# A change to a kernel

A Trainium2 kernel in Tile. Each change is traced through the code before it is run; then its result is given, and at the end why.

## The inputs

From the reference program:

~~~python
D_MODEL = 2048
BATCH = 1
SEQ = 512
DEPTH = 1
DEC_BATCH = 8
DEC_SEQ = 4
PAST_LEN = 4096
PAGE_SIZE = 128
MIX_WIDTH = D_MODEL
ATTN_WIDTH = MIX_WIDTH // 2
POOL_WIDTH = MIX_WIDTH - ATTN_WIDTH
HEAD_DIM = 64
N_HEADS_A = ATTN_WIDTH // HEAD_DIM
DILATED_CONFIGS = ((128, 1), (512, 4), (2048, 16))
MAX_WINDOW = max(w for w, _ in DILATED_CONFIGS)
BLOCK = 128
POOL_WINDOWS = (2, 4, 8, 16)
N_POOL_GROUPS = len(POOL_WINDOWS)
POOL_GROUP_DIM = POOL_WIDTH // N_POOL_GROUPS
POOL_STATE = max(POOL_WINDOWS) - 1
NUM_BUCKETS = 32
MAX_DISTANCE = MAX_WINDOW
D_FF = -(-8 * D_MODEL // (3 * 256)) * 256
IN_COLS = 3 * ATTN_WIDTH + POOL_WIDTH
EPS = 1e-6
kernel_name = "hymba_dilated_pool_decoder_step"
_drawn_inputs = setup_inputs
def setup_inputs(seed: int = 0) -> dict:
    key = jax.random.key(seed)
    ks = jax.random.split(key, 16)
    win_cache = min(MAX_WINDOW, PAST_LEN)
    nrm = jax.random.normal
    f32 = jnp.float32
    return {
        "x_prompt": nrm(ks[0], (BATCH, SEQ, D_MODEL), f32),
        "x_sample": nrm(ks[1], (DEC_BATCH, DEC_SEQ, D_MODEL), f32),
        "cache_k": nrm(ks[2], (DEPTH, DEC_BATCH, win_cache, N_HEADS_A, HEAD_DIM), f32),
        "cache_v": nrm(ks[3], (DEPTH, DEC_BATCH, win_cache, N_HEADS_A, HEAD_DIM), f32),
        "state_pool": nrm(ks[4], (DEPTH, DEC_BATCH, POOL_STATE, POOL_WIDTH), f32),
        "rel_bias": 0.5 * nrm(ks[5], (NUM_BUCKETS, N_HEADS_A), f32),
        "norm_mix": 1.0 + 0.05 * nrm(ks[6], (DEPTH, D_MODEL), f32),
        "w_in": nrm(ks[7], (DEPTH, D_MODEL, IN_COLS), f32) * D_MODEL ** -0.5,
        "w_pool": nrm(ks[8], (DEPTH, N_POOL_GROUPS, POOL_GROUP_DIM, POOL_GROUP_DIM), f32) * POOL_GROUP_DIM ** -0.5,
        "pool_scale": 1.0 + 0.05 * nrm(ks[9], (DEPTH, POOL_WIDTH), f32),
        "w_out": nrm(ks[10], (DEPTH, MIX_WIDTH, D_MODEL), f32) * MIX_WIDTH ** -0.5,
        "norm_ffn": 1.0 + 0.05 * nrm(ks[11], (DEPTH, D_MODEL), f32),
        "w_gate": nrm(ks[12], (DEPTH, D_MODEL, D_FF), f32) * D_MODEL ** -0.5,
        "w_up": nrm(ks[13], (DEPTH, D_MODEL, D_FF), f32) * D_MODEL ** -0.5,
        "w_down": nrm(ks[14], (DEPTH, D_FF, D_MODEL), f32) * D_FF ** -0.5,
        "norm_final": 1.0 + 0.05 * nrm(ks[15], (D_MODEL,), f32),
    }
def setup_inputs(seed=0):
    import zlib
    import numpy as np
    out = dict(_drawn_inputs(seed))
    spreads = {}
    factors = {}
    for name, (base, spread) in spreads.items():
        noise = np.random.default_rng([zlib.crc32(name.encode()), seed]).standard_normal(out[name].shape)
        drawn = base * np.exp(spread * noise) if base else spread * noise
        out[name] = __import__('jax').numpy.asarray(drawn.astype(out[name].dtype))
    for name, factor in factors.items():
        out[name] = (out[name] * factor).astype(out[name].dtype)
    return out
~~~

## The kernel

This version passes the check below.

~~~python
import math
from collections import deque
from contextlib import ExitStack
import numpy as np
import concourse.bass as bass
import concourse.tile as tile
from concourse import mybir
F32 = mybir.dt.float32
F32R = mybir.dt.float32r
AF = mybir.ActivationFunctionType
ALU = mybir.AluOpType
AX = mybir.AxisListType
PSUM = bass.MemoryType.PSUM
DRAM = bass.MemoryType.DRAM
P = 128
DM = 2048
KT = DM // P
SEQ = 512
DB, DT = 8, 4
NS = DB * DT
TOK = SEQ + NS
HALF = TOK // 2
H, DH = 16, 64
FF = 5632
NFF = FF // P
NB = 32
WC = 2048
EPS = 1e-6
NEG = -1.0e30
CONFIGS = ((128, 1), (512, 4), (2048, 16))
POOL_W = (2, 4, 8, 16)
PST = 15
KEYS = [i for i in range(WC - 512) if i % 16 < DT] + list(range(WC - 512, WC))
NK = len(KEYS)
NJ = NK // P
NL = NK + NS
HL = NL // 2
NK1 = HL - NS
PIECE = 2048
U_ORDER = [6, 7, 4, 5, 2, 3, 0, 1]
CHUNK = 8
def bucket(d):
    if d < NB // 2:
        return max(d, 0)
    v = np.log(np.float32(d) / np.float32(NB // 2)) / np.float32(math.log(WC / (NB // 2))) * np.float32(NB // 2)
    return min(NB // 2 + int(v), NB - 1)
def mult(d):
    return sum(1 for w, s in CONFIGS if 0 <= d <= w and d % s == 0)
def split12(x):
    m, e = np.frexp(np.float64(x))
    hi = np.ldexp(np.round(m * 4096) / 4096, e)
    return np.float32(hi), np.float32(np.float64(x) - hi)
def constants():
    c = {}
    c33 = np.zeros((NB + 1, 640), np.float32)
    for x in range(640):
        d = 511 - x
        n = mult(d)
        if n:
            c33[bucket(d), x] = 1.0
            c33[NB, x] = math.log(n)
        else:
            c33[NB, x] = NEG
    c["c33"] = c33
    boh = np.zeros((P, NL), np.float32)
    brow = np.zeros((16, NL), np.float32)
    for k in range(NL):
        for t in range(DT):
            d = WC + t - KEYS[k] if k < NK else t - (k - NK) % DT
            n = mult(d)
            if n:
                boh[t * NB + bucket(d), k] = 1.0
                brow[t, k], brow[4 + t, k] = split12(math.log(n))
            else:
                brow[t, k] = NEG
        if k >= NK:
            for b in range(DB):
                if b != (k - NK) // DT:
                    brow[8 + b, k] = NEG
    c["boh"], c["brow"] = boh, brow
    r = np.arange(P)
    rh, rb, rl, rt = r // 64, r // 8 % 8, r // 4 % 2, r % 4
    sel = np.zeros((16, P), np.float32)
    for t in range(DT):
        sel[t] = sel[4 + t] = rt == t
    for b in range(DB):
        sel[8 + b] = rb == b
    c["sel"] = sel
    c["delta"] = (r[:, None] // NB == np.arange(DT)[None]).astype(np.float32)
    vm = (rb[:, None, None] % 4 == np.arange(4)[None, :, None]) & (rl[:, None, None] == np.arange(P)[None, None] // 64)
    c["vmask"] = vm.astype(np.float32)
    c["sel64"] = ((rh * 32 + rb * 4 + rt)[:, None] == np.arange(64)[None]).astype(np.float32)
    c["rcnt"] = np.ascontiguousarray(np.broadcast_to(1.0 / np.arange(1, 17, dtype=np.float32), (P, 16)))
    c["ident"] = np.eye(P, dtype=np.float32)
    return c
class Stream:
    def __init__(self, nc, pool, units, width, ahead_dma, ahead_prep, held):
        self.nc, self.pool, self.units, self.width = nc, pool, units, width
        self.ahead_dma, self.ahead_prep, self.held = ahead_dma, ahead_prep, held
        self.nd = self.np = self.nu = 0
        self.raw, self.parts = {}, {}
    def load(self, upto):
        while self.nd < min(len(self.units), upto):
            ap = self.units[self.nd]
            t = self.pool.tile([P, self.width, P], F32, tag="raw", name="raw", bufs=self.ahead_dma)
            self.nc.sync.dma_start(t[:, :ap.shape[1]], ap)
            self.raw[self.nd] = (t, ap.shape[1])
            self.nd += 1
    def prep(self, upto):
        nc = self.nc
        bufs = self.ahead_prep + self.held
        while self.np < min(len(self.units), upto):
            self.load(self.np + 1)
            t, n = self.raw.pop(self.np)
            hi = self.pool.tile([P, self.width, P], F32R, tag="whi", name="whi", bufs=bufs)
            lo = self.pool.tile([P, self.width, P], F32R, tag="wlo", name="wlo", bufs=bufs)
            nc.scalar.activation(hi[:, :n], t[:, :n], AF.Copy)
            nc.vector.tensor_sub(lo[:, :n], t[:, :n], hi[:, :n].bitcast(F32))
            self.parts[self.np] = (hi, lo, n)
            self.np += 1
    def next(self):
        self.prep(self.nu + 1 + self.ahead_prep)
        self.load(self.np + self.ahead_dma)
        r = self.parts.pop(self.nu)
        self.nu += 1
        return r
def program(ctx, tc, a):
    nc = tc.nc
    ctx.enter_context(tc.manual_schedule())
    def pool(name, side="left", **k):
        return tc.tile_pool(name=name, bufs=1, side=side, **k)
    cst = ctx.enter_context(pool("cst"))
    dr = ctx.enter_context(tc.tile_pool(name="dr", bufs=1, space=DRAM))
    pacc = ctx.enter_context(tc.tile_pool(name="pacc", bufs=1, space=PSUM))
    dma = nc.sync.dma_start
    gains = cst.tile([P, 3, KT], F32, name="gains")
    nc.scalar.dma_start(gains, a["gains"])
    ones = cst.tile([P, P], F32, name="ones")
    nc.gpsimd.memset(ones, 1.0 / DM)
    mixd = [dr.tile([P, TOK], F32, name=f"mixd{i}") for i in range(KT)]
    x1d = [dr.tile([P, TOK], F32, name=f"x1d{i}") for i in range(KT)]
    def two(t):
        return t.rearrange("p (a b) -> p a b", a=2)
    def acc_tile():
        return pacc.tile([P, 2, 512], F32, tag="acc", name="acc", bufs=2)
    def mm3(acc, wh, wl, xh, xl, i, kt, start, stop):
        for h in range(2):
            c = slice(h * HALF, (h + 1) * HALF)
            o = acc[:, h, :HALF]
            nc.tensor.matmul(o, wh[:, i, :], xh[:, kt, c], start=start, stop=False)
            nc.tensor.matmul(o, wh[:, i, :], xl[:, kt, c], start=False, stop=False)
            nc.tensor.matmul(o, wl[:, i, :], xh[:, kt, c], start=False, stop=stop)
    def inv_rms(pool, ssum, acc, out):
        for h in range(2):
            nc.tensor.matmul(acc[:, h, :HALF], ones, ssum[:, h * HALF:(h + 1) * HALF], start=True, stop=True)
        v = pool.tile([P, TOK], F32, name="rv", tag="rv")
        s = pool.tile([P, TOK], F32, name="rs", tag="rs")
        nc.vector.tensor_scalar(two(v), acc[:, :, :HALF], EPS, None, op0=ALU.add)
        nc.scalar.activation(s, v, AF.Sqrt)
        nc.vector.reciprocal(out, s)
        nc.vector.tensor_mul(s, out, out)
        nc.vector.tensor_mul(s, s, v)
        nc.vector.tensor_scalar(s, s, -0.5, 1.5, op0=ALU.mult, op1=ALU.add)
        nc.vector.tensor_mul(out, out, s)
    UW = 4
    NU = KT // UW
    u_order = U_ORDER
    order = []
    for hp in range(8):
        order += [hp, 8 + hp, 16 + hp]
    order += [24 + ft for ft in u_order]
    col = lambda w, nt, u: w[nt][:, UW * u:UW * u + UW, :]
    units = []
    for u in range(NU):
        units += [col(a["w_in"], nt, u) for nt in order[:2]]
    for nt in order[2:]:
        units += [col(a["w_in"], nt, u) for u in range(NU)]
    for nt in range(KT):
        units += [col(a["w_out"], nt, u) for u in range(NU)]
    chunks = [(c, min(CHUNK, NFF - c)) for c in range(0, NFF, CHUNK)]
    for c, n in chunks:
        for f in range(c, c + n):
            for w in ("w_gate", "w_up"):
                units += [col(a[w], f, u) for u in range(NU)]
        for nt in range(KT):
            units += [a["w_down"][nt][:, k:k + UW, :] for k in range(c, c + n, UW)]
    pa = ExitStack()
    wpa = ctx.enter_context(pool("wpa"))
    ws = Stream(nc, wpa, units, UW, 5, 2, 2)
    hp_ = pa.enter_context(pool("hp"))
    hH = hp_.tile([P, KT, TOK], F32R, name="hH")
    hL = hp_.tile([P, KT, TOK], F32R, name="hL")
    rinv = hp_.tile([P, TOK], F32, name="rinv")
    ep = ctx.enter_context(pool("ep", side="right"))
    psx = ExitStack()
    pS = psx.enter_context(tc.tile_pool(name="pS", bufs=1, space=PSUM))
    accq, acck = acc_tile(), acc_tile()
    with pool("st", side="right") as sp:
        ssum = sp.tile([P, TOK], F32, name="ssum")
        xts = [None] * KT
        def load_x(lo, hi):
            for kt in range(lo, hi):
                xts[kt] = sp.tile([P, TOK], F32, name="xt", tag="xt", bufs=KT)
                dma(xts[kt], a["xT"][kt])
        def norm_step(kt):
            x = xts[kt]
            gcol = gains[:, 0, kt:kt + 1]
            nc.scalar.activation(hH[:, kt, :], x, AF.Copy, scale=gcol)
            nc.vector.scalar_tensor_tensor(hL[:, kt, :], x, gcol, hH[:, kt, :].bitcast(F32), op0=ALU.mult,
                                           op1=ALU.subtract)
        def square_step(kt):
            if kt == 0:
                nc.scalar.activation(ssum, xts[kt], AF.Square)
            else:
                sq = sp.tile([P, TOK], F32, name="sq", tag="sq", bufs=2)
                nc.scalar.activation(sq, xts[kt], AF.Square)
                nc.vector.tensor_add(ssum, ssum, sq)
        load_x(0, 1)
        ws.load(2)
        load_x(1, 4)
        ws.load(4)
        load_x(4, 8)
        ws.load(5)
        load_x(8, KT)
        norm_step(0)
        ws.prep(2)
        norm_step(1)
        for u in range(NU):
            wq, wk = ws.next(), ws.next()
            for i in range(UW):
                kt = UW * u + i
                if kt + 2 < KT:
                    norm_step(kt + 2)
                square_step(kt)
                for acc, w in ((accq, wq), (acck, wk)):
                    mm3(acc, w[0], w[1], hH, hL, i, kt, kt == 0, kt == KT - 1)
        racc = pS.tile([P, 2, 512], F32, tag="samp", name="racc")
        inv_rms(sp, ssum, racc, rinv)
    ra = ExitStack()
    at = ra.enter_context(pool("at", side="right"))
    pieces = []
    for g in range(4):
        for kh in range(2):
            for bl in range(4):
                pieces.append((a["ck0"] if kh == 0 else a["ck1"])[g, bl])
        for j in range(NJ):
            pieces.append(a["cv"][g, j])
    NBUF = 3
    loaded = deque()
    state = {"n": 0}
    ident = at.tile([P, P], F32, name="ident")
    rb33 = at.tile([NB + 1, H], F32, name="rb33")
    rb4 = at.tile([P, H], F32, name="rb4")
    delta = at.tile([P, DT], F32, name="delta")
    bohR = at.tile([P, NL], F32R, name="bohR")
    browR = at.tile([16, NL], F32R, name="browR")
    selR = at.tile([16, P], F32R, name="selR")
    vmask = at.tile([P, 4, P], F32, name="vmask")
    sel64 = at.tile([P, 64], F32, name="sel64")
    btH = at.tile([P, 4, P], F32R, name="btH")
    btL = at.tile([P, 4, P], F32R, name="btL")
    qz = [at.tile([P, 2, 160], F32, name=f"qz{i}") for i in range(4)]
    qd = [at.tile([P, 2, 32], F32, name=f"qd{i}") for i in range(4)]
    kn = [at.tile([P, NS], F32, name=f"kn{i}") for i in range(4)]
    vn = [at.tile([P, P], F32, name=f"vn{i}") for i in range(4)]
    pt7 = at.tile([P, P], F32, name="pt7")
    fd = dr.tile([H, P, 640], F32, name="fd")
    kvp = [None]
    def load_piece():
        n = state["n"]
        if n < len(pieces):
            src = pieces[n]
            t = kvp[0].tile([P, PIECE], F32, tag="kv", name="kv", bufs=NBUF)
            w = src.shape[1] * src.shape[2]
            v = t[:, :w].rearrange("p (c k) -> p c k", c=src.shape[1])
            dma(v, src)
            loaded.append(v)
            state["n"] = n + 1
    def setup_steps():
        for t in qz + qd + vn + [pt7]:
            nc.gpsimd.memset(t, 0.0)
        with pool("tmp", side="right") as tmp:
            nc.gpsimd.memset(rb33, 1.0)
            dma(rb33[:NB], a["rel_bias"])
            c33 = tmp.tile([NB + 1, 640], F32, name="c33")
            dma(c33, a["c33"])
            dma(ident, a["ident"])
            for t in range(DT):
                dma(rb4[t * NB:(t + 1) * NB], a["rel_bias"])
            dma(delta, a["delta"])
            boh = tmp.tile([P, NL], F32, name="boh")
            dma(boh, a["boh"])
            brow = tmp.tile([16, NL], F32, name="brow")
            dma(brow, a["brow"])
            sel = tmp.tile([16, P], F32, name="sel")
            dma(sel, a["sel"])
            dma(vmask, a["vmask"])
            dma(sel64, a["sel64"])
            yield
            f_sb = tmp.tile([H, 640], F32, name="f_sb")
            fps = pS.tile([P, 2, 512], F32, tag="samp", name="fps")
            for i in range(2):
                nc.tensor.matmul(fps[:H, i, :320], rb33, c33[:, 320 * i:320 * i + 320], start=True, stop=True)
            nc.vector.tensor_copy(f_sb.rearrange("p (a b) -> p a b", a=2), fps[:H, :, :320])
            dma(fd, f_sb[:, None, :].to_broadcast([H, P, 640]))
            yield
            rbH = tmp.tile([P, H], F32R, name="rbH")
            rbL = tmp.tile([P, H], F32R, name="rbL")
            nc.scalar.activation(rbH, rb4, AF.Copy)
            nc.vector.tensor_sub(rbL, rb4, rbH.bitcast(F32))
            nc.scalar.activation(bohR, boh, AF.Copy)
            nc.scalar.activation(browR, brow, AF.Copy)
            nc.scalar.activation(selR, sel, AF.Copy)
            yield
            for src, dst in ((rbH, btH), (rbL, btL)):
                for g in range(4):
                    for hpl in range(2):
                        for hl in range(2):
                            h = 4 * g + 2 * hpl + hl
                            o = dst[:, g, hpl * 64:hpl * 64 + 64].rearrange("p (b l t) -> p b l t", b=DB, l=2)[:, :, hl]
                            nc.vector.tensor_scalar(o, delta[:, None, :].to_broadcast([P, DB, DT]),
                                                    src[:, h:h + 1].bitcast(F32), None, op0=ALU.mult)
                    if g % 2:
                        yield
        kvp[0] = ra.enter_context(pool("kvp", side="right"))
        for _ in range(NBUF):
            load_piece()
        yield
    qT, kT, vT, spl = {}, {}, {}, {}
    def q_out(hp, acc):
        qT[hp] = ep.tile([P, TOK], F32, name="qT", tag="tA")
        nc.vector.scalar_tensor_tensor(two(qT[hp]), acc[:, :, :HALF], DH ** -0.5, two(rinv), op0=ALU.mult, op1=ALU.mult)
    def k_out(hp, acc):
        kT[hp] = ep.tile([P, TOK], F32, name="kT", tag="tB")
        nc.vector.tensor_mul(two(kT[hp]), acc[:, :, :HALF], two(rinv))
        dma(a["k"][hp], kT[hp])
    def v_out(hp, acc):
        vT[hp] = at.tile([P, TOK], F32, name="vT", tag="vT", bufs=2)
        nc.vector.tensor_mul(two(vT[hp]), acc[:, :, :HALF], two(rinv))
        dma(a["v"][hp], vT[hp])
    def spread(hp):
        q, k = qT.pop(hp), kT.pop(hp)
        p = hp % 4
        for hl in range(2):
            r = slice(64 * hl, 64 * hl + 64)
            qs = q[r, SEQ:].rearrange("p (h b t) -> p h b t", h=2, b=4)
            z = qz[p][r].rearrange("p h (b c) -> p h b c", b=4)[:, :, :, 4 * hl:4 * hl + 4]
            nc.vector.tensor_copy(z, qs)
            d = qd[p][r].rearrange("p h (b c) -> p h b c", b=4)[:, :, :, 4 * hl:4 * hl + 4]
            nc.vector.tensor_copy(d, qs)
        nc.vector.tensor_copy(kn[p], k[:, SEQ:])
        t = []
        for n, s in (("q", q), ("k", k)):
            hi = at.tile([P, SEQ], F32R, name=n + "h", tag=n + "h")
            lo = at.tile([P, SEQ], F32R, name=n + "l", tag=n + "l")
            nc.scalar.activation(hi, s[:, :SEQ], AF.Copy)
            nc.vector.tensor_sub(lo, s[:, :SEQ], hi.bitcast(F32))
            t += [hi, lo]
        spl[hp] = t
    def prompt_steps(hp):
        qh, ql, kh, kl = spl.pop(hp)
        v = vT.pop(hp)
        th = []
        for s in range(2):
            t = at.tile([P, SEQ], F32, name="th", tag=f"th{s}")
            dma(t, bass.AP(tensor=fd.tensor, offset=fd.offset + (2 * hp + s) * P * 640 + 127, ap=[[639, P], [1, SEQ]]))
            th.append(t)
        pt = pS.tile([P, 4, P], F32, tag="T", name="tps")
        for j in range(4):
            nc.tensor.transpose(pt[:, j], v[:, j * P:(j + 1) * P], ident)
        vtok = at.tile([P, 4, P], F32, name="vtok", tag="vtok")
        nc.vector.tensor_copy(vtok, pt)
        yield
        pt = pS.tile([P, 4, P], F32, tag="T", name="tps")
        nc.tensor.transpose(pt[:NS, 0], v[:, SEQ:], ident)
        nc.vector.tensor_copy(vn[hp % 4][:NS], pt[:NS, 0])
        yield
        ptt = [at.tile([P, 3, SEQ], F32, name="ptt", tag=f"ptt{s}") for s in range(2)]
        probs, sms = {}, {}
        def scores(n):
            i, s = divmod(n, 2)
            w = (i + 1) * P
            r = slice(64 * s, 64 * s + 64)
            c = slice(i * P, (i + 1) * P)
            ps = pS.tile([P, 512], F32, tag="S", name="S")
            o = ps[:, :w]
            nc.tensor.matmul(o, qh[r, c], kh[r, :w], start=True, stop=False)
            nc.tensor.matmul(o, qh[r, c], kl[r, :w], start=False, stop=False)
            nc.tensor.matmul(o, ql[r, c], kh[r, :w], start=False, stop=True)
            prob = at.tile([P, SEQ], F32, name="prob", tag="prob", bufs=3)
            sm = at.tile([P, 4], F32, name="sm", tag="sm", bufs=4)
            nc.vector.tensor_tensor_reduce(prob[:, :w], o, th[s][:, SEQ - w:], 1.0, NEG, op0=ALU.add, op1=ALU.max,
                                           accum_out=sm[:, 0:1])
            nc.vector.tensor_scalar(sm[:, 1:2], sm[:, 0:1], -1.0, None, op0=ALU.mult)
            nc.scalar.activation(prob[:, :w], prob[:, :w], AF.Exp, bias=sm[:, 1:2], accum_out=sm[:, 2:3])
            probs[n], sms[n] = prob, sm
        def scaled(n):
            w = (n // 2 + 1) * P
            sm = sms.pop(n)
            nc.vector.reciprocal(sm[:, 3:4], sm[:, 2:3])
            nc.vector.tensor_scalar(probs[n][:, :w], probs[n][:, :w], sm[:, 3:4], None, op0=ALU.mult)
        def turned(n):
            i, s = divmod(n, 2)
            prob = probs.pop(n)
            pt = pS.tile([P, 4, P], F32, tag="T", name="tps")
            for j in range(i + 1):
                nc.tensor.transpose(pt[:, j], prob[:, j * P:(j + 1) * P], ident)
            m = min(i + 1, 3)
            nc.vector.tensor_copy(ptt[s][:, :m, i * P:(i + 1) * P], pt[:, :m])
            if i == 3:
                nc.scalar.activation(ptt[s][:, 1, :P], pt[:, 3], AF.Copy)
        for n in range(10):
            if n >= 2:
                turned(n - 2)
            if n < 8:
                scores(n)
            if 1 <= n < 9:
                scaled(n - 1)
            yield
        po = pS.tile([P, 512], F32, tag="S", name="O")
        for j in range(4):
            for s in range(2):
                rhs = ptt[s][:, j, j * P:] if j < 3 else ptt[s][:, 1, :P]
                nc.tensor.matmul(po[64 * s:64 * s + 64, j * P:], vtok[:, j, 64 * s:64 * s + 64], rhs,
                                 start=(j == 0), stop=(j == 3), skip_group_check=True)
            if j % 2:
                yield
        m = at.tile([P, SEQ], F32, name="mp", tag="mp")
        nc.vector.tensor_copy(m, po)
        dma(mixd[hp][:, :SEQ], m)
        yield
    def sample_steps(g):
        ps = pS.tile([P, 2, 512], F32, tag="samp", name="SS")
        par = [(2 * g + hpl) % 4 for hpl in range(2)]
        for kh in range(2):
            o = ps[:, kh, :HL]
            ks = slice(kh * HL, (kh + 1) * HL)
            nc.tensor.matmul(o, btH[:, g], bohR[:, ks], start=True, stop=False, skip_group_check=True)
            if kh:
                for c in range(4):
                    nc.tensor.matmul(ps[32 * c:32 * c + 32, 1, NK1:HL], qd[par[c // 2]][:, c % 2],
                                     kn[par[c // 2]], start=False, stop=False, skip_group_check=True)
            for bl in range(4):
                kv = loaded.popleft()
                for c in range(4):
                    nc.tensor.matmul(ps[32 * c:32 * c + 32, kh, :kv.shape[2]],
                                     qz[par[c // 2]][:, c % 2, 32 * bl:32 * bl + 32], kv[:, c],
                                     start=False, stop=False, skip_group_check=True)
                load_piece()
                yield
            nc.tensor.matmul(o, btL[:, g], bohR[:, ks], start=False, stop=False, skip_group_check=True)
            nc.tensor.matmul(o, selR, browR[:, ks], start=False, stop=True, skip_group_check=True)
            yield
        sm = at.tile([P, 4], F32, name="sm", tag="sms", bufs=2)
        prob = at.tile([P, NL], F32, name="sprob", tag="sprob")
        nc.vector.tensor_reduce(sm[:, 0:1], ps[:, :, :HL], axis=AX.XY, op=ALU.max)
        nc.vector.tensor_scalar(sm[:, 1:2], sm[:, 0:1], -1.0, None, op0=ALU.mult)
        nc.scalar.activation(prob.rearrange("p (a b) -> p a b", a=2), ps[:, :, :HL], AF.Exp, bias=sm[:, 1:2],
                             accum_out=sm[:, 2:3])
        yield
        nc.vector.reciprocal(sm[:, 3:4], sm[:, 2:3])
        nc.vector.tensor_scalar(prob, prob, sm[:, 3:4], None, op0=ALU.mult)
        yield
        ptr = at.tile([P, NJ, P], F32, name="ptr", tag="ptr")
        for half in range(2):
            pt = pS.tile([P, 4, P], F32, tag="T", name="tps")
            for jj in range(4):
                j = 4 * half + jj
                if j < NJ:
                    nc.tensor.transpose(pt[:, jj], prob[:, j * P:(j + 1) * P], ident)
                else:
                    nc.tensor.transpose(pt[:NS, jj], prob[:, j * P:], ident)
            if half == 0:
                nc.vector.tensor_copy(ptr[:, :4], pt)
            else:
                nc.vector.tensor_copy(ptr[:, 4:], pt[:, :3])
                nc.vector.tensor_copy(pt7[:NS], pt[:NS, 3])
            yield
        pot = pS.tile([P, 2, 512], F32, tag="samp", name="SO")
        po = pot[:, 0]
        for j in range(NJ + 1):
            kv = loaded.popleft() if j < NJ else None
            for c in range(4):
                l = (ptr[:, j] if j < NJ else pt7)[:, 32 * c:32 * c + 32]
                if j < NJ:
                    r = kv.rearrange("p c (b f) -> p c b f", b=DB)[:, c // 2, 4 * (c % 2):4 * (c % 2) + 4]
                else:
                    r = vn[par[c // 2]][:, None, :].to_broadcast([P, 4, P])
                nc.tensor.matmul(po[32 * c:32 * c + 32, :].rearrange("p (b f) -> p b f", b=4), l, r,
                                 start=(j == 0), stop=(j == NJ), skip_group_check=True)
            if j < NJ:
                load_piece()
            yield
        vm = at.tile([P, 4, P], F32, name="vm", tag="vm")
        nc.vector.tensor_mul(vm, po.rearrange("p (b f) -> p b f", b=4), vmask)
        yield
        for b in range(4):
            nc.tensor.matmul(pot[:, 1, :64], vm[:, b], sel64, start=(b == 0), stop=(b == 3))
        m = at.tile([P, 64], F32, name="ms", tag="ms")
        nc.vector.tensor_copy(m, pot[:, 1, :64])
        for hpl in range(2):
            dma(mixd[2 * g + hpl][:, SEQ:], m[:, 32 * hpl:32 * hpl + 32])
        yield
    zH, zL = {}, {}
    PAD = 16
    psc = ep.tile([P, 8], F32, name="psc")
    rcnt = ep.tile([P, 16], F32, name="rcnt")
    def u_out(ft, acc):
        g, w = ft // 2, POOL_W[ft // 2]
        st = ep.tile([P, DB, PST], F32, name="st", tag="st")
        dma(st, a["state"][:, ft])
        u = ep.tile([P, PAD + TOK], F32, name="u", tag="tA")
        nc.gpsimd.memset(u[:, :PAD], 0.0)
        nc.vector.tensor_mul(two(u[:, PAD:]), acc[:, :, :HALF], two(rinv))
        dma(a["pp"][ft], u[:, PAD + SEQ - PST:PAD + SEQ])
        uc = ep.tile([P, DB, PST + DT], F32, name="uc", tag="uc")
        nc.vector.tensor_copy(uc[:, :, :PST], st)
        nc.vector.tensor_copy(uc[:, :, PST:], u[:, PAD + SEQ:].rearrange("p (b t) -> p b t", b=DB))
        dma(a["sp"][ft], uc[:, :, DT:])
        z = ep.tile([P, TOK], F32, name="z", tag="tB")
        cur, sh, lvl = u, 1, 0
        while sh < w:
            lo = PAD - (w - 2 * sh)
            nxt = ep.tile([P, PAD + SEQ], F32, name="ps", tag=f"ps{lvl % 2}")
            nc.vector.tensor_add(nxt[:, lo:], cur[:, lo:PAD + SEQ], cur[:, lo - sh:PAD + SEQ - sh])
            cur, sh, lvl = nxt, 2 * sh, lvl + 1
        nc.vector.tensor_mul(z[:, :w - 1], cur[:, PAD:PAD + w - 1], rcnt[:, :w - 1])
        nc.vector.tensor_sub(z[:, :w - 1], z[:, :w - 1], u[:, PAD:PAD + w - 1])
        nc.vector.scalar_tensor_tensor(z[:, w - 1:SEQ], cur[:, PAD + w - 1:], 1.0 / w, u[:, PAD + w - 1:PAD + SEQ],
                                       op0=ALU.mult, op1=ALU.subtract)
        cur, sh, lvl = uc, 1, 0
        while sh < w:
            lo = PST - (w - 2 * sh)
            nxt = ep.tile([P, DB, PST + DT], F32, name="ss", tag=f"ss{lvl % 2}")
            nc.vector.tensor_add(nxt[:, :, lo:], cur[:, :, lo:], cur[:, :, lo - sh:PST + DT - sh])
            cur, sh, lvl = nxt, 2 * sh, lvl + 1
        nc.vector.scalar_tensor_tensor(z[:, SEQ:].rearrange("p (b t) -> p b t", b=DB), cur[:, :, PST:], 1.0 / w,
                                       uc[:, :, PST:], op0=ALU.mult, op1=ALU.subtract)
        if ft % 2 == 0:
            zH[g] = ep.tile([P, 2, TOK], F32R, name="zH", tag="zH")
            zL[g] = ep.tile([P, 2, TOK], F32R, name="zL", tag="zL")
        nc.scalar.activation(zH[g][:, ft % 2], z, AF.Copy)
        nc.vector.tensor_sub(zL[g][:, ft % 2], z, zH[g][:, ft % 2].bitcast(F32))
    wpp = {}
    def pool_weights(g):
        raw = ep.tile([P, 2, 256], F32, name="wpr", tag="wpr")
        dma(raw, a["w_pool"][:, g])
        wH = ep.tile([P, 2, 256], F32R, name="wpH", tag="wpH")
        wL = ep.tile([P, 2, 256], F32R, name="wpL", tag="wpL")
        nc.scalar.activation(wH, raw, AF.Copy)
        nc.vector.tensor_sub(wL, raw, wH.bitcast(F32))
        wpp[g] = (wH, wL)
    def pool_out(g, psum, done):
        wH, wL = wpp.pop(g)
        for n in range(2):
            m = ep.tile([P, TOK], F32, name="pm", tag="pm")
            for h in range(2):
                o = psum[0].tile([P, 512], F32, tag="S", name="pout", bufs=psum[1])[:, :HALF]
                c = slice(h * HALF, (h + 1) * HALF)
                f = slice(n * P, (n + 1) * P)
                for i in range(2):
                    nc.tensor.matmul(o, wH[:, i, f], zH[g][:, i, c], start=(i == 0), stop=False)
                    nc.tensor.matmul(o, wH[:, i, f], zL[g][:, i, c], start=False, stop=False)
                    nc.tensor.matmul(o, wL[:, i, f], zH[g][:, i, c], start=False, stop=(i == 1))
                nc.vector.tensor_scalar(m[:, c], o, psc[:, 2 * g + n:2 * g + n + 1], None, op0=ALU.mult)
            done(8 + 2 * g + n, m)
            yield
    def project(acc):
        for u in range(NU):
            wh, wl, _ = ws.next()
            for i in range(UW):
                kt = UW * u + i
                mm3(acc, wh, wl, hH, hL, i, kt, kt == 0, kt == KT - 1)
                yield
    def run(gen, n=10 ** 6):
        for _ in range(n):
            if next(gen, 0) == 0:
                return False
        return True
    SPAN = 3 * KT
    S_FROM, S_TO = 2 * SPAN, 29 * KT
    S_STEPS, P_STEPS = 4 * 27, 16
    clock = {"d": 2 * KT, "s": 0, "p": 0}
    samples = deque()
    prompt = [setup_steps()]
    def tick(lo, hi):
        clock["d"] += 1
        d = clock["d"]
        while prompt and clock["p"] < (d - lo) * P_STEPS / (hi - lo):
            clock["p"] += 1
            if not run(prompt[0], 1):
                prompt.pop()
        while samples and clock["s"] < (d - S_FROM) * S_STEPS / (S_TO - S_FROM):
            clock["s"] += 1
            if not run(samples[0], 1):
                samples.popleft()
    q_out(0, accq)
    k_out(0, acck)
    for hp in range(8):
        for what, out in enumerate((q_out, k_out, v_out)):
            if hp == 0 and what < 2:
                continue
            acc = acc_tile()
            for _ in project(acc):
                tick(SPAN * hp + (2 * KT if hp == 0 else 0), SPAN * hp + SPAN - 2)
            out(hp, acc)
        while prompt:
            if not run(prompt[0]):
                prompt.pop()
        clock["p"] = 0
        spread(hp)
        prompt.append(prompt_steps(hp))
        if hp % 2:
            samples.append(sample_steps(hp // 2))
    dma(psc, a["pool_scale"])
    dma(rcnt, a["rcnt"])
    def finish(queue):
        while queue:
            run(queue.pop())
    def to_dram(kt, m):
        dma(mixd[kt], m)
    def mix_in(kt, t):
        nc.scalar.activation(mH[:, kt], t, AF.Copy)
        nc.vector.tensor_sub(mL[:, kt], t, mH[:, kt].bitcast(F32))
    def mix_load(kt):
        t = mp.tile([P, TOK], F32, name="mst", tag="mst", bufs=2)
        dma(t, mixd[kt])
        mix_in(kt, t)
    pb = ExitStack()
    mixes = deque()
    pools = deque()
    pp = [pS, 1]
    for n, ft in enumerate(u_order):
        if n == 6:
            finish(prompt)
            while samples:
                run(samples.popleft())
            ra.close()
            psx.close()
            mp = pb.enter_context(pool("mp", side="right"))
            mH = mp.tile([P, KT, TOK], F32R, name="mH")
            mL = mp.tile([P, KT, TOK], F32R, name="mL")
            pp[:] = [pb.enter_context(tc.tile_pool(name="pw", bufs=1, space=PSUM)), 2]
            mixes.extend(list(range(8)) + [8 + f for f in u_order[:4]])
        acc = acc_tile()
        for i, _ in enumerate(project(acc)):
            tick(8 * SPAN, 8 * SPAN + 3 * KT)
            if pools and i in (10, 12):
                run(pools[0], 1)
            if mixes and i % 2:
                mix_load(mixes.popleft())
        pools.clear()
        if n % 2 == 0:
            pool_weights(ft // 2)
        u_out(ft, acc)
        if n % 2:
            pools.append(pool_out(ft // 2, pp, to_dram if n < 4 else mix_in))
    pa.close()
    m_order = list(range(8)) + [8 + f for f in u_order]
    hp2 = ctx.enter_context(pool("hp2"))
    h2H = hp2.tile([P, KT, TOK], F32R, name="h2H")
    h2L = hp2.tile([P, KT, TOK], F32R, name="h2L")
    rinv2 = hp2.tile([P, TOK], F32, name="rinv2")
    ssum2 = hp2.tile([P, TOK], F32, name="ssum2")
    xs = {}
    def load_x2(nt):
        xs[nt] = mp.tile([P, TOK], F32, name="xr", tag="xr", bufs=2)
        dma(xs[nt], a["xT"][nt])
    load_x2(0)
    for nt in range(16):
        if nt + 1 < 16:
            load_x2(nt + 1)
        acc = acc_tile()
        for u in range(NU):
            wh, wl, _ = ws.next()
            for i in range(UW):
                j = UW * u + i
                if pools and j in (12, 13):
                    run(pools[0], 1)
                mm3(acc, wh, wl, mH, mL, i, m_order[j], j == 0, j == KT - 1)
        pools.clear()
        x1 = mp.tile([P, TOK], F32, name="x1", tag="x1", bufs=2)
        nc.vector.tensor_add(two(x1), acc[:, :, :HALF], two(xs.pop(nt)))
        gcol = gains[:, 1, nt:nt + 1]
        nc.scalar.activation(h2H[:, nt], x1, AF.Copy, scale=gcol)
        nc.vector.scalar_tensor_tensor(h2L[:, nt], x1, gcol, h2H[:, nt].bitcast(F32), op0=ALU.mult, op1=ALU.subtract)
        dma(x1d[nt], x1)
        if nt == 0:
            nc.scalar.activation(ssum2, x1, AF.Square)
        else:
            sq = mp.tile([P, TOK], F32, name="sq2", tag="sq2", bufs=2)
            nc.scalar.activation(sq, x1, AF.Square)
            nc.vector.tensor_add(ssum2, ssum2, sq)
    pb.close()
    fp = ctx.enter_context(pool("fp"))
    pac2 = ctx.enter_context(tc.tile_pool(name="pac2", bufs=1, space=PSUM))
    x2 = fp.tile([P, KT, TOK], F32, name="x2")
    for nt in range(16):
        dma(x2[:, nt], x1d[nt])
    ssum3 = fp.tile([P, TOK], F32, name="ssum3")
    gH = fp.tile([P, CHUNK, TOK], F32R, name="gH")
    gL = fp.tile([P, CHUNK, TOK], F32R, name="gL")
    flip = [0]
    def acc4():
        flip[0] ^= 1
        if flip[0]:
            return pac2.tile([P, 2, 512], F32, tag="acc2", name="acc2", bufs=2)
        return acc_tile()
    for ci, (c0, n) in enumerate(chunks):
        for f in range(n):
            ag, au = acc4(), acc4()
            for wi, acc in enumerate((ag, au)):
                for u in range(NU):
                    wh, wl, _ = ws.next()
                    for i in range(UW):
                        kt = UW * u + i
                        mm3(acc, wh, wl, h2H, h2L, i, kt, kt == 0, kt == KT - 1)
                if ci == 0 and f == 0 and wi == 0:
                    inv_rms(fp, ssum2, acc4(), rinv2)
            t1 = fp.tile([P, TOK], F32, name="t1", tag="t1")
            t2 = fp.tile([P, TOK], F32, name="t2", tag="t2")
            nc.vector.tensor_mul(two(t1), ag[:, :, :HALF], two(rinv2))
            nc.scalar.activation(t1, t1, AF.Silu)
            nc.vector.tensor_mul(two(t2), au[:, :, :HALF], two(rinv2))
            nc.vector.tensor_mul(t1, t1, t2)
            nc.scalar.activation(gH[:, f], t1, AF.Copy)
            nc.vector.tensor_sub(gL[:, f], t1, gH[:, f].bitcast(F32))
        last = ci == len(chunks) - 1
        for nt in range(16):
            acc = acc4()
            for u in range(n // UW):
                wh, wl, _ = ws.next()
                for i in range(UW):
                    k = UW * u + i
                    mm3(acc, wh, wl, gH, gL, i, k, k == 0, k == n - 1)
            nc.vector.tensor_add(two(x2[:, nt]), acc[:, :, :HALF], two(x2[:, nt]))
            if last:
                if nt == 0:
                    nc.scalar.activation(ssum3, x2[:, nt], AF.Square)
                else:
                    sq = fp.tile([P, TOK], F32, name="t2", tag="t2")
                    nc.scalar.activation(sq, x2[:, nt], AF.Square)
                    nc.vector.tensor_add(ssum3, ssum3, sq)
    racc = acc4()
    inv_rms(fp, ssum3, racc, rinv2)
    for nt in range(16):
        nc.vector.scalar_tensor_tensor(x2[:, nt], x2[:, nt], gains[:, 2, nt:nt + 1], rinv2, op0=ALU.mult,
                                       op1=ALU.mult)
        nc.sync.dma_start(a["y"][nt], x2[:, nt])
def kernel(**inputs):
    import concourse.bacc as bacc
    from concourse.bass_utils import run_bass_kernel_spmd
    i = {k: np.asarray(v) for k, v in inputs.items()}
    con = np.ascontiguousarray
    def tiles(w):
        k, n = w.shape
        return con(w.reshape(k // P, P, n // P, P).transpose(2, 1, 0, 3))
    x = np.concatenate([i["x_prompt"][0], i["x_sample"].reshape(NS, DM)], 0)
    ins = constants()
    ins["xT"] = con(x.T.reshape(KT, P, TOK))
    ins["w_in"] = tiles(i["w_in"][0])
    wo = i["w_out"][0].reshape(KT, P, DM)
    ins["w_out"] = tiles(wo[list(range(8)) + [8 + f for f in U_ORDER]].reshape(DM, DM))
    ins["w_gate"] = tiles(i["w_gate"][0])
    ins["w_up"] = tiles(i["w_up"][0])
    ins["w_down"] = tiles(i["w_down"][0])
    ins["w_pool"] = con(i["w_pool"][0].reshape(4, 2, P, 256).transpose(2, 0, 1, 3))
    ins["pool_scale"] = con(i["pool_scale"][0].reshape(8, P).T)
    g = np.stack([i["norm_mix"][0], i["norm_ffn"][0], i["norm_final"]])
    ins["gains"] = con(g.reshape(3, KT, P).transpose(2, 0, 1))
    ins["rel_bias"] = con(i["rel_bias"])
    ins["state"] = con(i["state_pool"][0].reshape(DB, PST, 8, P).transpose(3, 2, 0, 1))
    ck = i["cache_k"][0][:, KEYS].reshape(2, 4, NK, 4, 2, P)
    ck = ck.transpose(3, 1, 5, 4, 0, 2).reshape(4, 4, P, 4, NK)
    ins["ck0"], ins["ck1"] = con(ck[..., :HL]), con(ck[..., HL:])
    cv = i["cache_v"][0][:, KEYS].reshape(DB, NJ, P, 4, 2, P)
    ins["cv"] = con(cv.transpose(3, 1, 2, 4, 0, 5)).reshape(4, NJ, P, 2, DB * P)
    outs = {"y": (KT, P, TOK), "k": (8, P, TOK), "v": (8, P, TOK), "pp": (8, P, PST), "sp": (8, P, DB, PST)}
    nc = bacc.Bacc("TRN2", target_bir_lowering=False, num_devices=1, dynamic_dma_scratch_size=1024)
    a = {n: nc.dram_tensor(n, v.shape, mybir.dt.from_np(v.dtype), kind="ExternalInput").ap() for n, v in ins.items()}
    for n, s in outs.items():
        a[n] = nc.dram_tensor(n, s, F32, kind="ExternalOutput").ap()
    with tile.TileContext(nc) as tc, ExitStack() as ctx:
        program(ctx, tc, a)
    res = run_bass_kernel_spmd(nc, [ins], core_ids=[0]).results[0]
    y = res["y"].reshape(DM, TOK).T
    k = res["k"].reshape(H * DH, TOK).T
    v = res["v"].reshape(H * DH, TOK).T
    pp = res["pp"].reshape(8 * P, PST).T
    sp = res["sp"].reshape(8 * P, DB, PST).transpose(1, 2, 0)
    return (con(y[:SEQ])[None], con(y[SEQ:]).reshape(DB, DT, DM),
            con(k[:SEQ]).reshape(1, 1, SEQ, H, DH), con(v[:SEQ]).reshape(1, 1, SEQ, H, DH), con(pp)[None, None],
            con(k[SEQ:]).reshape(1, DB, DT, H, DH), con(v[SEQ:]).reshape(1, DB, DT, H, DH), con(sp)[None])
~~~

## The check

Each version is built for the chip and then run in the instruction-level simulator with its race detector on. The run must end, and the outputs must be finite and agree with the reference within bounds. A version can fail by a data race, a semaphore race, a deadlock, NaN or inf, wrong values, a read of memory that it has not written, or a refusal by the build. The simulator fills memory that was never written with NaN and refuses most reads of bytes that still belong to an earlier tile. Tile gives a tile its slot at its first write; tiles of one tag take their slots in the order in which the code first writes them, while other ready work may be reordered; a deadlock over slots is found when the kernel is built.

## Change 1, to the kernel above

~~~diff
--- before.py
+++ after.py
@@ -137,6 +137,7 @@
     nc.scalar.dma_start(gains, a["gains"])
     ones = cst.tile([P, P], F32, name="ones")
     nc.gpsimd.memset(ones, 1.0 / DM)
+    fd = dr.tile([H, P, 640], F32, name="fd")
     mixd = [dr.tile([P, TOK], F32, name=f"mixd{i}") for i in range(KT)]
     x1d = [dr.tile([P, TOK], F32, name=f"x1d{i}") for i in range(KT)]
     def two(t):
@@ -150,12 +151,13 @@
             nc.tensor.matmul(o, wh[:, i, :], xh[:, kt, c], start=start, stop=False)
             nc.tensor.matmul(o, wh[:, i, :], xl[:, kt, c], start=False, stop=False)
             nc.tensor.matmul(o, wl[:, i, :], xh[:, kt, c], start=False, stop=stop)
-    def inv_rms(pool, ssum, acc, out):
-        for h in range(2):
-            nc.tensor.matmul(acc[:, h, :HALF], ones, ssum[:, h * HALF:(h + 1) * HALF], start=True, stop=True)
+    def inv_rms(pool, ssum, banks, out):
         v = pool.tile([P, TOK], F32, name="rv", tag="rv")
         s = pool.tile([P, TOK], F32, name="rs", tag="rs")
-        nc.vector.tensor_scalar(two(v), acc[:, :, :HALF], EPS, None, op0=ALU.add)
+        for h in range(2):
+            c = slice(h * HALF, (h + 1) * HALF)
+            nc.tensor.matmul(banks[h][:, :HALF], ones, ssum[:, c], start=True, stop=True)
+            nc.vector.tensor_scalar(v[:, c], banks[h][:, :HALF], EPS, None, op0=ALU.add)
         nc.scalar.activation(s, v, AF.Sqrt)
         nc.vector.reciprocal(out, s)
         nc.vector.tensor_mul(s, out, out)
@@ -196,6 +198,15 @@
     pS = psx.enter_context(tc.tile_pool(name="pS", bufs=1, space=PSUM))
     accq, acck = acc_tile(), acc_tile()
     with pool("st", side="right") as sp:
+        rb33 = sp.tile([NB + 1, H], F32, name="rb33")
+        nc.gpsimd.memset(rb33, 1.0)
+        nc.scalar.dma_start(rb33[:NB], a["rel_bias"])
+        c33 = sp.tile([NB + 1, 640], F32, name="c33")
+        nc.scalar.dma_start(c33, a["c33"])
+        f_sb = sp.tile([H, 640], F32, name="f_sb")
+        fps = pS.tile([P, 2, 512], F32, tag="samp", name="fps")
+        for i in range(2):
+            nc.tensor.matmul(fps[:H, i, :320], rb33, c33[:, 320 * i:320 * i + 320], start=True, stop=True)
         ssum = sp.tile([P, TOK], F32, name="ssum")
         xts = [None] * KT
         def load_x(lo, hi):
@@ -222,6 +233,8 @@
         load_x(4, 8)
         ws.load(5)
         load_x(8, KT)
+        nc.vector.tensor_copy(f_sb.rearrange("p (a b) -> p a b", a=2), fps[:H, :, :320])
+        dma(fd, f_sb[:, None, :].to_broadcast([H, P, 640]))
         norm_step(0)
         ws.prep(2)
         norm_step(1)
@@ -234,8 +247,7 @@
                 square_step(kt)
                 for acc, w in ((accq, wq), (acck, wk)):
                     mm3(acc, w[0], w[1], hH, hL, i, kt, kt == 0, kt == KT - 1)
-        racc = pS.tile([P, 2, 512], F32, tag="samp", name="racc")
-        inv_rms(sp, ssum, racc, rinv)
+        inv_rms(sp, ssum, [pS.tile([P, 512], F32, tag=t, name="racc") for t in "ST"], rinv)
     ra = ExitStack()
     at = ra.enter_context(pool("at", side="right"))
     pieces = []
@@ -249,7 +261,6 @@
     loaded = deque()
     state = {"n": 0}
     ident = at.tile([P, P], F32, name="ident")
-    rb33 = at.tile([NB + 1, H], F32, name="rb33")
     rb4 = at.tile([P, H], F32, name="rb4")
     delta = at.tile([P, DT], F32, name="delta")
     bohR = at.tile([P, NL], F32R, name="bohR")
@@ -264,7 +275,6 @@
     kn = [at.tile([P, NS], F32, name=f"kn{i}") for i in range(4)]
     vn = [at.tile([P, P], F32, name=f"vn{i}") for i in range(4)]
     pt7 = at.tile([P, P], F32, name="pt7")
-    fd = dr.tile([H, P, 640], F32, name="fd")
     kvp = [None]
     def load_piece():
         n = state["n"]
@@ -280,10 +290,6 @@
         for t in qz + qd + vn + [pt7]:
             nc.gpsimd.memset(t, 0.0)
         with pool("tmp", side="right") as tmp:
-            nc.gpsimd.memset(rb33, 1.0)
-            dma(rb33[:NB], a["rel_bias"])
-            c33 = tmp.tile([NB + 1, 640], F32, name="c33")
-            dma(c33, a["c33"])
             dma(ident, a["ident"])
             for t in range(DT):
                 dma(rb4[t * NB:(t + 1) * NB], a["rel_bias"])
@@ -296,13 +302,6 @@
             dma(sel, a["sel"])
             dma(vmask, a["vmask"])
             dma(sel64, a["sel64"])
-            yield
-            f_sb = tmp.tile([H, 640], F32, name="f_sb")
-            fps = pS.tile([P, 2, 512], F32, tag="samp", name="fps")
-            for i in range(2):
-                nc.tensor.matmul(fps[:H, i, :320], rb33, c33[:, 320 * i:320 * i + 320], start=True, stop=True)
-            nc.vector.tensor_copy(f_sb.rearrange("p (a b) -> p a b", a=2), fps[:H, :, :320])
-            dma(fd, f_sb[:, None, :].to_broadcast([H, P, 640]))
             yield
             rbH = tmp.tile([P, H], F32R, name="rbH")
             rbL = tmp.tile([P, H], F32R, name="rbL")
@@ -447,7 +446,7 @@
                                      qz[par[c // 2]][:, c % 2, 32 * bl:32 * bl + 32], kv[:, c],
                                      start=False, stop=False, skip_group_check=True)
                 load_piece()
-                yield
+                yield 1
             nc.tensor.matmul(o, btL[:, g], bohR[:, ks], start=False, stop=False, skip_group_check=True)
             nc.tensor.matmul(o, selR, browR[:, ks], start=False, stop=True, skip_group_check=True)
             yield
@@ -490,7 +489,7 @@
                                  start=(j == 0), stop=(j == NJ), skip_group_check=True)
             if j < NJ:
                 load_piece()
-            yield
+            yield 1
         vm = at.tile([P, 4, P], F32, name="vm", tag="vm")
         nc.vector.tensor_mul(vm, po.rearrange("p (b f) -> p b f", b=4), vmask)
         yield
@@ -513,10 +512,12 @@
         nc.gpsimd.memset(u[:, :PAD], 0.0)
         nc.vector.tensor_mul(two(u[:, PAD:]), acc[:, :, :HALF], two(rinv))
         dma(a["pp"][ft], u[:, PAD + SEQ - PST:PAD + SEQ])
+        yield
         uc = ep.tile([P, DB, PST + DT], F32, name="uc", tag="uc")
         nc.vector.tensor_copy(uc[:, :, :PST], st)
         nc.vector.tensor_copy(uc[:, :, PST:], u[:, PAD + SEQ:].rearrange("p (b t) -> p b t", b=DB))
         dma(a["sp"][ft], uc[:, :, DT:])
+        yield
         z = ep.tile([P, TOK], F32, name="z", tag="tB")
         cur, sh, lvl = u, 1, 0
         while sh < w:
@@ -524,10 +525,12 @@
             nxt = ep.tile([P, PAD + SEQ], F32, name="ps", tag=f"ps{lvl % 2}")
             nc.vector.tensor_add(nxt[:, lo:], cur[:, lo:PAD + SEQ], cur[:, lo - sh:PAD + SEQ - sh])
             cur, sh, lvl = nxt, 2 * sh, lvl + 1
+            yield
         nc.vector.tensor_mul(z[:, :w - 1], cur[:, PAD:PAD + w - 1], rcnt[:, :w - 1])
         nc.vector.tensor_sub(z[:, :w - 1], z[:, :w - 1], u[:, PAD:PAD + w - 1])
         nc.vector.scalar_tensor_tensor(z[:, w - 1:SEQ], cur[:, PAD + w - 1:], 1.0 / w, u[:, PAD + w - 1:PAD + SEQ],
                                        op0=ALU.mult, op1=ALU.subtract)
+        yield
         cur, sh, lvl = uc, 1, 0
         while sh < w:
             lo = PST - (w - 2 * sh)
@@ -536,6 +539,7 @@
             cur, sh, lvl = nxt, 2 * sh, lvl + 1
         nc.vector.scalar_tensor_tensor(z[:, SEQ:].rearrange("p (b t) -> p b t", b=DB), cur[:, :, PST:], 1.0 / w,
                                        uc[:, :, PST:], op0=ALU.mult, op1=ALU.subtract)
+        yield
         if ft % 2 == 0:
             zH[g] = ep.tile([P, 2, TOK], F32R, name="zH", tag="zH")
             zL[g] = ep.tile([P, 2, TOK], F32R, name="zL", tag="zL")
@@ -573,13 +577,18 @@
                 mm3(acc, wh, wl, hH, hL, i, kt, kt == 0, kt == KT - 1)
                 yield
     def run(gen, n=10 ** 6):
+        r = 0
         for _ in range(n):
-            if next(gen, 0) == 0:
-                return False
-        return True
+            r = next(gen, -1)
+            if r == -1:
+                return -1
+        return r or 0
+    def finish(queue):
+        while queue:
+            run(queue.pop())
     SPAN = 3 * KT
     S_FROM, S_TO = 2 * SPAN, 29 * KT
-    S_STEPS, P_STEPS = 4 * 27, 16
+    S_STEPS, P_STEPS = 4 * 16, 16
     clock = {"d": 2 * KT, "s": 0, "p": 0}
     samples = deque()
     prompt = [setup_steps()]
@@ -588,25 +597,27 @@
         d = clock["d"]
         while prompt and clock["p"] < (d - lo) * P_STEPS / (hi - lo):
             clock["p"] += 1
-            if not run(prompt[0], 1):
+            if run(prompt[0], 1) < 0:
                 prompt.pop()
         while samples and clock["s"] < (d - S_FROM) * S_STEPS / (S_TO - S_FROM):
+            r = run(samples[0], 1)
+            if r < 0:
+                samples.popleft()
+            elif r == 0:
+                break
             clock["s"] += 1
-            if not run(samples[0], 1):
-                samples.popleft()
-    q_out(0, accq)
-    k_out(0, acck)
     for hp in range(8):
         for what, out in enumerate((q_out, k_out, v_out)):
             if hp == 0 and what < 2:
                 continue
-            acc = acc_tile()
+            acc = acc_tile() if hp else pS.tile([P, 2, 512], F32, tag="samp", name="acc0")
             for _ in project(acc):
                 tick(SPAN * hp + (2 * KT if hp == 0 else 0), SPAN * hp + SPAN - 2)
+            if hp == 0:
+                q_out(0, accq)
+                k_out(0, acck)
             out(hp, acc)
-        while prompt:
-            if not run(prompt[0]):
-                prompt.pop()
+        finish(prompt)
         clock["p"] = 0
         spread(hp)
         prompt.append(prompt_steps(hp))
@@ -614,18 +625,18 @@
             samples.append(sample_steps(hp // 2))
     dma(psc, a["pool_scale"])
     dma(rcnt, a["rcnt"])
-    def finish(queue):
-        while queue:
-            run(queue.pop())
     def to_dram(kt, m):
         dma(mixd[kt], m)
     def mix_in(kt, t):
         nc.scalar.activation(mH[:, kt], t, AF.Copy)
         nc.vector.tensor_sub(mL[:, kt], t, mH[:, kt].bitcast(F32))
-    def mix_load(kt):
-        t = mp.tile([P, TOK], F32, name="mst", tag="mst", bufs=2)
-        dma(t, mixd[kt])
-        mix_in(kt, t)
+    staged = deque()
+    def mix_load():
+        if mixes:
+            kt = mixes.popleft()
+            t = mp.tile([P, TOK], F32, name="mst", tag="mst", bufs=4)
+            dma(t, mixd[kt])
+            staged.append((kt, t))
     pb = ExitStack()
     mixes = deque()
     pools = deque()
@@ -642,17 +653,20 @@
             mL = mp.tile([P, KT, TOK], F32R, name="mL")
             pp[:] = [pb.enter_context(tc.tile_pool(name="pw", bufs=1, space=PSUM)), 2]
             mixes.extend(list(range(8)) + [8 + f for f in u_order[:4]])
+            for _ in range(4):
+                mix_load()
         acc = acc_tile()
         for i, _ in enumerate(project(acc)):
             tick(8 * SPAN, 8 * SPAN + 3 * KT)
-            if pools and i in (10, 12):
-                run(pools[0], 1)
-            if mixes and i % 2:
-                mix_load(mixes.popleft())
-        pools.clear()
+            if pools and run(pools[0], 1) < 0:
+                pools.popleft()
+            if staged and i % 2 and (n > 6 or i > 5):
+                mix_in(*staged.popleft())
+                mix_load()
         if n % 2 == 0:
             pool_weights(ft // 2)
-        u_out(ft, acc)
+        pools.append(u_out(ft, acc))
+        run(pools[0], 1)
         if n % 2:
             pools.append(pool_out(ft // 2, pp, to_dram if n < 4 else mix_in))
     pa.close()
@@ -675,10 +689,9 @@
             wh, wl, _ = ws.next()
             for i in range(UW):
                 j = UW * u + i
-                if pools and j in (12, 13):
-                    run(pools[0], 1)
+                if pools and run(pools[0], 1) < 0:
+                    pools.popleft()
                 mm3(acc, wh, wl, mH, mL, i, m_order[j], j == 0, j == KT - 1)
-        pools.clear()
         x1 = mp.tile([P, TOK], F32, name="x1", tag="x1", bufs=2)
         nc.vector.tensor_add(two(x1), acc[:, :, :HALF], two(xs.pop(nt)))
         gcol = gains[:, 1, nt:nt + 1]
@@ -716,7 +729,8 @@
                         kt = UW * u + i
                         mm3(acc, wh, wl, h2H, h2L, i, kt, kt == 0, kt == KT - 1)
                 if ci == 0 and f == 0 and wi == 0:
-                    inv_rms(fp, ssum2, acc4(), rinv2)
+                    racc = acc4()
+                    inv_rms(fp, ssum2, (racc[:, 0], racc[:, 1]), rinv2)
             t1 = fp.tile([P, TOK], F32, name="t1", tag="t1")
             t2 = fp.tile([P, TOK], F32, name="t2", tag="t2")
             nc.vector.tensor_mul(two(t1), ag[:, :, :HALF], two(rinv2))
@@ -742,7 +756,7 @@
                     nc.scalar.activation(sq, x2[:, nt], AF.Square)
                     nc.vector.tensor_add(ssum3, ssum3, sq)
     racc = acc4()
-    inv_rms(fp, ssum3, racc, rinv2)
+    inv_rms(fp, ssum3, (racc[:, 0], racc[:, 1]), rinv2)
     for nt in range(16):
         nc.vector.scalar_tensor_tensor(x2[:, nt], x2[:, nt], gains[:, 2, nt:nt + 1], rinv2, op0=ALU.mult,
                                        op1=ALU.mult)
~~~

### Trace

1. The hunks in order.
   - `fd` moves up within `dr`.
   - `inv_rms` takes two banks and interleaves matmul and add.
   - The `rb33`, `c33`, `f_sb`, `fps` work moves into the `st` pool, before the first norm step; `fps` uses PSUM tag `samp`.
   - The first `racc` becomes two one-bank tiles, on tags `S` and `T`.
   - `setup_steps` loses that work and one yield.
   - `sample_steps` marks 16 yields as `yield 1`.
   - `u_out` becomes a generator.
   - `run` returns -1, 0 or 1, `finish` moves up, and `S_STEPS` becomes 64.
   - `tick` stops at a zero step of a sample.
   - `q_out(0)` and `k_out(0)` come after the first V projection, whose accumulator is on `samp`.
   - `mix_load` stages four tiles.
   - `pools` is advanced at every step of a projection instead of at i = 10 and 12.
   - The other `inv_rms` calls pass two bank views.

2. Moved bias work. `nc.gpsimd.memset(rb33, 1.0)` fills all 33 rows, then the DMA writes rows 0 to 31, and `c33` is fully loaded before the matmul. `fps[:H, i, :320]` is written for i = 0 and 1, and the copy reads exactly those columns. `fd` is written before any `th` load and lives in `dr`, which stays open. Every byte has a writer under its own name.

3. PSUM space. `pacc` holds 2 × 2 banks; `pS` holds `samp` 2, `S` 1 and `T` 1, making 8. Is `samp` free for `acc0`? `fps` is copied out before `acc0`'s first matmul. `acc0` is read by `v_out(0)`, and the first `SS` comes only in the hp = 2 span. The two `racc` tiles are read inside `inv_rms` before `S` and `T` are used again. These handovers have their readers ahead of the next writer in code order.

4. SBUF at n = 6, in bytes: `hp` 71,808, `wpa` 26,624, `cst` about 704, `ep` about 28,064, and `mp` 91,392 with `mst` at four slots. That is 218,592; with `hp2` (73,984) in place of `hp` it is 220,768. Against 229,376 less a 1,024 scratch, about 7 KiB remain.

5. `run` and `tick`. `next(gen, -1)` gives None for a bare yield, so `r or 0` is 0. At the end of a generator it gives -1. `finish` drains each generator to its end. `NK` = 384 + 512 = 896, so `NJ` = 7 and a sample generator has 8 + 8 = 16 counted yields plus its end, 17.

6. Is `qz` overwritten too early by slower samples? The rate is 64/368 = 0.174 per tick from d = 96. Sample 0 ends near d = 190; `spread(4)` comes at 240. Sample 1 ends near 290; `spread(6)` comes at 336. Sample 2 ends near 385. Sample 3 ends by about 480 or is drained at n == 6. `vn` of the odd head, for example `prompt_steps(1)` at d 97 to 144, is written before the last `SO` step of sample 0. The samples keep their data.

7. `u_out` as a generator: yields after `pp`, after `sp`, one per level of the first `while`, one after the prompt part of `z`, one after the sample part. For ft = 7, w = 16, the levels are sh = 1, 2, 4, 8, so there are 2 + 4 + 1 + 1 = 8 yields and the ninth run returns -1. `run(pools[0], 1)` at the append is run 1; the previous entries were popped by then, so `pools[0]` is the new one.

8. Where does `pool_out(3)` start? It is appended at the end of n = 1. In n = 2, trip i performs run i + 2 of `u_out(7)`: i = 0 is run 2, i = 6 is run 8, i = 7 is run 9, which pops it. So `pool_out(3)` takes its first run at i = 8 and its second at i = 9.

9. What holds tag `S` then? `prompt_steps(7)` is advanced by `tick(8 * SPAN, 8 * SPAN + 3 * KT)`, that is lo = 384, hi = 432, with `clock["p"]` reset to 0. The condition is p < (d − 384)/3. Its runs: 1 and 2 are V transposes, 3 to 12 the ten score trips, 13 allocates `po` on tag `S` and issues j = 0, 1, 14 issues j = 2, 3, and 15 does `nc.vector.tensor_copy(m, po)`. Run k happens when d − 384 first exceeds 3(k − 1): run 13 at 37, run 14 at 40, run 15 at 43. In n = 2 the tick of trip i has d − 384 = 33 + i, so these are i = 4, i = 7 and i = 10.

10. The collision. At i = 8, `pool_out(3)` asks `psum[0].tile([P, 512], F32, tag="S", name="pout", bufs=psum[1])` with `pp = [pS, 1]`: one slot, held by `po`, whose only reader is issued at i = 10. The old code ran `pool_out` at i = 10 and 12, after that tick's run 15, so `po` was read first.

11. Does it become a cycle? In issue order TensorE meets the `pout` matmul, which needs `po` released. VectorE meets `nc.vector.tensor_scalar(m[:, c], o, ...)` of i = 8, which needs that matmul, ahead of `tensor_copy(m, po)` of i = 10, which would release `po`. The Trainium skill's PSUM page says VectorE's queue is strict FIFO, so the copy cannot pass the blocked scaling. TensorE waits for VectorE and VectorE for TensorE.

12. Could reordering undo it? The copy of `po` is ready once run 14's matmuls are done, and a free scheduler could put it first. The program enters `tc.manual_schedule()`, which by its name keeps the written order; its body is not printed. With the order kept, the cycle is certain.

13. Other places, briefly.
    - `zH[2]` is written by `u_out(4)` after `pool_out(3)` ends at i = 10, in n = 3.
    - `mixes`: 12 tiles, 5 consumed in n = 6 and 7 of 8 odd trips in n = 7.
    - The last `pool_out` feeds `mH` rows 8 and 9 at j = 5 and 6, and `m_order` reads them at j = 14 and 15.
    - From n = 6 on, `pout` comes from `pw` with two slots and no `po` is alive.

14. Weighing. Values, space and writers hold as far as traced. One fault stands: between i = 7 and i = 10 of the third pool projection, tag `S` is requested while `po` still waits for its copy. The forecast is a deadlock over that slot, found at the build; the doubt is only whether the scheduler moves the copy ahead.

Verdict before the run: it deadlocks (chance of passing: 14 in 100).

### Result

The version deadlocked.

~~~text
DeadlockException: Deadlock detected!
Tile u_5839 (needed by I-5840, InstMemset from kernel.py::512) is waiting for a slot of tag 'tA' of pool 'ep' (bufs=1); all of that tag's slots are held by u_5645.
Tile pout_5545 (needed by I-5546, InstMatmult from kernel.py::566) is waiting for a slot of tag 'S' of pool 'pS' (bufs=1); all of that tag's slots are held by O_5483.
If the tiles on a line above must be live at the same time, raise bufs= for their tag or give some of them another tag.
  line 797, in kernel: with tile.TileContext(nc) as tc, ExitStack() as ctx:
~~~

## Trying a fix

Steps 8 to 11 found this fault: `pout_5545` is the tile `pool_out(3)` requests at i = 8, and `O_5483` is `po` of `prompt_steps(7)`. The wait of `u_5839` for `u_5645` on `tA` follows from blocked VectorE. A repair must give `pout` a slot never held across a yield: tag `T`.

~~~diff
--- before.py
+++ after.py
@@ -560,5 +560,5 @@
             m = ep.tile([P, TOK], F32, name="pm", tag="pm")
             for h in range(2):
-                o = psum[0].tile([P, 512], F32, tag="S", name="pout", bufs=psum[1])[:, :HALF]
+                o = psum[0].tile([P, 512], F32, tag="T", name="pout", bufs=psum[1])[:, :HALF]
                 c = slice(h * HALF, (h + 1) * HALF)
                 f = slice(n * P, (n + 1) * P)
~~~

Every `T` user in `prompt_steps` and `sample_steps` issues its copies before its yield, and `pool_out` scales each half before asking again, so a request for `T` never precedes the reader that frees it. `po` keeps `S` alone until its copy. Both tiles are one bank, so `pS` stays at four; `pw` still has two slots. The remaining risk is a fault elsewhere in the large change, hidden by the build's stop; the handovers traced from n = 2 to the first output projection show none. Chance of passing: 88 in 100.

The patched version passed the check.

The run confirms that the build and the check pass with `pout` on tag `T`; it was not run on a chip. The patch cures the fault and keeps every hunk, but `pout` now shares one slot with the transposes of `prompt_steps` and `sample_steps`. "A repair must give `pout` a slot never held across a yield" is too strong: holding `pool_out(3)` back to i = 10, behind that trip's tick, would also put the copy first.

## Why change 1 failed

The rule is one slot per tag at `bufs=1`, and it comes from the code and the message: the last reader of the tile that holds the slot must not wait, through an engine's order or through data, for the next tile's first write. Here the two are on different engines: the copy of `po` stands on VectorE behind a scaling that reads what the `pout` matmul on TensorE writes.

In the first kernel `if pools and i in (10, 12)` kept it. The copy of `po` at i = 10 came from `tick`, which runs before `pool_out` in that same trip.

On a chip. The build stops while the instructions are being ordered, so no program exists and nothing reaches a chip.

The trace in hindsight. The forecast was right, and steps 8 to 11 decided it. Step 12 rested on a guess about `tc.manual_schedule()`, whose body is not printed; the deadlock settles that the copy of `po` was not brought ahead. The trace did not foresee the `tA` line, likely downstream. The space total of step 4 and the sample timing of step 6 are consistent with the patched version, which shares those lines.

To carry over. When a change alters the pace of interleaved generators that share a one-slot tag, list the tiles that stay open across a `yield` and compute, trip by trip, whether another generator first writes that tag before the open tile's last reader is issued. Where it does, see whether that reader stands behind work that needs the new tile; if so, the two wait for each other.
